# A change to a kernel

A Trainium2 kernel in raw Bass. Each change is traced through the code before it is run; then its result is given, and at the end why.

## The inputs

From the reference program:

~~~python
D_MODEL = 1024
BATCH = 1
SEQ = 1024
DEPTH = 1
MIX_WIDTH = D_MODEL
POOL_WINDOWS = (2, 4, 8, 16)
N_POOL_GROUPS = 4
POOL_WIDTH = D_MODEL // 4
POOL_GROUP = POOL_WIDTH // N_POOL_GROUPS
CONV_WIDTH = D_MODEL // 4
CONV_HEADS = 4
CONV_K = 3
HEAD_DIM = 64
N_Q_HEADS = (D_MODEL // 2) // HEAD_DIM
N_KV_HEADS = 2
GQA_GROUP = N_Q_HEADS // N_KV_HEADS
Q_WIDTH = N_Q_HEADS * HEAD_DIM
KV_WIDTH = N_KV_HEADS * HEAD_DIM
WINDOW = 128
BLOCK = 128
IN_SIZES = (POOL_WIDTH, CONV_WIDTH, CONV_WIDTH, CONV_WIDTH, Q_WIDTH, KV_WIDTH, KV_WIDTH)
IN_WIDTH = POOL_WIDTH + 3 * CONV_WIDTH + Q_WIDTH + 2 * KV_WIDTH
D_FF = 2816
EPS = 1e-6
NEG_INF = -1e30
kernel_name = "hybrid_pool_conv_swa_sink_block"
_drawn_inputs = setup_inputs
def setup_inputs(seed: int = 0) -> dict:
    key = jax.random.key(seed)
    ks = jax.random.split(key, 16)
    f32 = jnp.float32
    def nrm(k, shape, scale):
        return jax.random.normal(k, shape, f32) * scale
    def gain(k, width):
        return 1.0 + 0.1 * jax.random.normal(k, (DEPTH, width), f32)
    return {
        "x": nrm(ks[0], (BATCH, SEQ, D_MODEL), 1.0),
        "norm_mix_pre": gain(ks[1], D_MODEL),
        "w_in": nrm(ks[2], (DEPTH, D_MODEL, IN_WIDTH), D_MODEL ** -0.5),
        "pool_w": nrm(ks[3], (DEPTH, N_POOL_GROUPS, POOL_GROUP, POOL_GROUP), POOL_GROUP ** -0.5),
        "pool_scale": gain(ks[4], POOL_WIDTH),
        "conv_w": nrm(ks[5], (DEPTH, CONV_K, CONV_WIDTH), CONV_K ** -0.5),
        "attn_sinks": nrm(ks[6], (DEPTH, N_Q_HEADS), 0.5),
        "w_o": nrm(ks[7], (DEPTH, MIX_WIDTH, D_MODEL), MIX_WIDTH ** -0.5),
        "norm_mix_post": gain(ks[8], D_MODEL),
        "norm_ffn_pre": gain(ks[9], D_MODEL),
        "ffn_w_up": nrm(ks[10], (DEPTH, D_MODEL, 2 * D_FF), D_MODEL ** -0.5),
        "ffn_conv_w": nrm(ks[11], (DEPTH, CONV_K, 2 * D_FF), CONV_K ** -0.5),
        "ffn_conv_b": nrm(ks[12], (DEPTH, 2 * D_FF), 0.02),
        "ffn_w_down": nrm(ks[13], (DEPTH, D_FF, D_MODEL), D_FF ** -0.5),
        "norm_ffn_post": gain(ks[14], D_MODEL),
    }
def setup_inputs(seed=0):
    import zlib
    import numpy as np
    out = dict(_drawn_inputs(seed))
    spreads = {}
    factors = {'attn_sinks': 8.0, 'ffn_conv_b': 3.532}
    for name, (base, spread) in spreads.items():
        noise = np.random.default_rng([zlib.crc32(name.encode()), seed]).standard_normal(out[name].shape)
        drawn = base * np.exp(spread * noise) if base else spread * noise
        out[name] = __import__('jax').numpy.asarray(drawn.astype(out[name].dtype))
    for name, factor in factors.items():
        out[name] = (out[name] * factor).astype(out[name].dtype)
    return out
~~~

## The kernel

This version passes the check below. Parts that the changes do not touch are left out, as marked.

~~~python
from contextlib import ExitStack
import concourse.bass as bass
import numpy as np
from concourse import mybir
F32 = mybir.dt.float32
F32R = mybir.dt.float32r
U32 = mybir.dt.uint32
ALU = mybir.AluOpType
ACT = mybir.ActivationFunctionType
AX = mybir.AxisListType
P = 128
SEQ = 1024
DM = 1024
KD = DM // P
NT = SEQ // P
HALF = 512
IN_W = 1792
NIN = IN_W // P
DFF = 2816
NF = DFF // P
# ... lines 21 to 27 left out
RAW = 4
SPLIT = 2
W_O0 = NIN
UP0 = W_O0 + KD
# ... lines 32 to 39 left out
PLAIN = 1
SEVEN = NF - PLAIN
# ... lines 42 to 46 left out
DOWN_RING = 6
LEAD = 2
TAIL = 4
RING = 6
ENTRY_LAST = (4, 5, 6, 7)
def build(nc, consts, x, norm_mix_pre, w_in, pool_w, pool_scale, conv_w, attn_sinks, w_o,
# ... lines 53 to 65 left out
    w_up_v = ffn_w_up[0].rearrange("(k p) c -> p k c", p=P)
    NC = consts.shape[1]
    ctx = ExitStack()
    with ctx:
        def alloc(stack, name, shape, dt=F32):
            return stack.enter_context(nc.sbuf_tensor(name, shape, dt))
        def sem(name):
            return ctx.enter_context(nc.semaphore(name))
# ... lines 74 to 137 left out
        xb2.close()
        xc = ExitStack()
        gain_b = alloc(xc, "gain_b", [P, DM])
        mhi_even = alloc(xc, "mhi_even", [P, KD, P], F32R)
        xres = alloc(xc, "xres", [P, DM])
        mlo_even = alloc(xc, "mlo_even", [P, KD, P], F32R)
        x2b = alloc(xc, "x2b", [P, 2, DM])
        mhi_odd = alloc(xc, "mhi_odd", [P, KD, P], F32R)
        mlo_odd = alloc(xc, "mlo_odd", [P, KD, P], F32R)
        hrow_c = alloc(xc, "hrow_c", [P, DM])
        mhi, mlo = (mhi_even, mhi_odd), (mlo_even, mlo_odd)
        xc.close()
        x1.close()
        x2_ = ExitStack()
        r_hi = [alloc(x2_, f"r_hi{i}", [P, 4, 4, P], F32R) for i in range(4)]
        r_lo = [alloc(x2_, f"r_lo{i}", [P, 4, 4, P], F32R) for i in range(4)]
        w2hi = alloc(x2_, "w2hi", [P, 2, DM], F32R)
        w2lo = alloc(x2_, "w2lo", [P, 2, DM], F32R)
        w_sums = alloc(x2_, "w_sums", [P, 4, HALF])
# ... lines 157 to 162 stand in the diff
        x2a.close()
        x3_ = ExitStack()
        dhi = alloc(x3_, "dhi", [P, 2, DM], F32R)
        dlo = alloc(x3_, "dlo", [P, 2, DM], F32R)
        x3_.close()
        r_raw = {0: wraw[:, 0:2, :].rearrange("p s (h c) -> p (s h) c", h=2),
                 2: wraw[:, 2:4, :].rearrange("p s (h c) -> p (s h) c", h=2),
                 1: r_full[1][:, :, :], 3: r_full[3][:, :, :]}
        act_sum = cst[:, 0:HALF]
        v_chan = pool_d[:, 1, :]
        ps = ctx.enter_context(nc.psum_tensor("ps", [P, 8, HALF], F32))
        def banks(b, n=2):
            return ps[:, b:b + n, :].rearrange("p b c -> p (b c)")
# ... lines 176 to 181 left out
        def pool_sc(i):
            return par_a[:, 4 * NF + i:4 * NF + i + 1]
        def conv_tap(j, c):
            at = 4 * NF + 2 + 2 * j + c
            return par_a[:, at:at + 1]
        def ffn_tap(j, f):
            return par_b[:, bass.ds(f, 1)] if j == 2 else par_a[:, bass.ds(2 * NF * j + f, 1)]
        def ffn_bias(f):
            return par_b[:, bass.ds(2 * NF + f, 1)]
# ... lines 191 to 198 left out
        landed = [sem(f"w_landed{i}") for i in range(RAW)]
# ... lines 200 to 204 left out
        w_copied = sem("down_weight_blocks_copied")
        w_summed = sem("down_weight_blocks_added")
# ... lines 207 to 212 stand in the diff
        par_turned = sem("params_transposed")
        par_ok = sem("params_ready")
# ... lines 215 to 218 left out
        hrow_ready = sem("hrow_ready")
        turned = sem("hrow_transposed")
        ht_rounded = sem("ht_rounded")
        ht_split = sem("ht_split")
# ... lines 223 to 250 left out
        wo_done = sem("wo_done")
        wo_norm = sem("wo_normed")
        x2_ready = sem("x2_ready")
        up_done = sem("up_done")
        neg_ready = sem("neg_bias_ready")
        quartered = sem("h2_quarters_added")
        r_taken = sem("h2_differences_taken_from_psum")
        r_made = sem("h2_differences_made")
        r_rounded = sem("h2_differences_rounded")
        r_split = sem("h2_differences_split")
        summed = sem("weight_sums_made")
        u_rounded = sem("weight_entries_rounded")
        u_split = sem("weight_entries_split")
        seven_done = sem("seven_products_done")
# ... lines 265 to 297 left out
        def buffer_saved(engine, p):
            engine.wait_ge(act_saved[p % 2], saved(p))
            if p >= HK:
                engine.wait_ge(act_added[p % 2], added(p))
        def sum_saved_of(engine, p):
            if p < HK:
                engine.wait_ge(sum_saved, 48 * (p + 1))
            else:
                engine.wait_ge(sum_added, 16 * (p + 1 - HK))
        def step_place(s, lo):
            at = s % DOWN_RING
            return (((w2lo if lo else w2hi), (wlo if lo else whi), (dlo if lo else dhi))[at // 2])[:, at % 2, :]
        def step_raw(s):
# ... lines 311 to 316 stand in the diff
            return hi[:, tiles, ks, :]
        def entry(q, i, lo):
            at = (4 * q + i) % RING
            if at < 2:
                return (w2lo if lo else w2hi)[:, at, :].rearrange("p (h c) -> p h c", h=2)
            if at < 4:
                return (wlo if lo else whi)[:, at - 2, :].rearrange("p (h c) -> p h c", h=2)
# ... lines 324 to 329 stand in the diff
            b = 4 * (pair % 2)
            return b, b + 1, b + 2, b + 3
        @block.sync
        def _(sp):
            def buffer_free(n):
                if not isinstance(n, int) or n >= RAW:
                    sp.wait_ge(w_split, n - RAW + 1)
            def load_in(n):
                c = IN_ORDER[n]
                buffer_free(n)
                sp.dma_start(wraw[:, n % RAW, :].rearrange("p (k c) -> p k c", k=KD),
                             w_in_v[:, :, c * P:(c + 1) * P]).then_inc(landed[n % RAW], 16)
            def load_wo(k):
                n = W_O0 + k
                buffer_free(n)
                sp.dma_start(wraw[:, n % RAW, :], w_o[0, k * P:(k + 1) * P, :])\
                  .then_inc(landed[n % RAW], 16)
            def load_up(n, slot, pair, val):
                buffer_free(n)
                sp.dma_start(wraw[:, slot, :].rearrange("p (k c) -> p k c", k=KD),
                             w_up_v[:, :, bass.ds(pair * P + val * DFF, P)])\
                  .then_inc(landed[slot], 16)
            def load_step(s):
                i, k = divmod(s, HK)
                if s < RAW:
                    sp.wait_ge(u_split, 4 * (SEVEN - 2 + s // 2) + 4)
                else:
                    sp.wait_ge(d_split, s - RAW + 1)
# ... lines 358 to 360 left out
                if s == HK:
                    for p in (NF - 2, NF - 1):
                        sp.wait_ge(act_saved[p % 2], saved(p))
                if s == 2 * HK:
                    for p in (NF - 2, NF - 1):
# ... lines 366 to 378 left out
                raw = step_raw(s)
                sp.dma_start(wraw[:, raw, 0:HALF], act_src).then_inc(down_landed[raw], 16)
                sp.dma_start(wraw[:, raw, HALF:], w_src).then_inc(down_landed[raw], 16)
# ... lines 382 to 391 stand in the diff
                                 w_up_v[:, :, p * P + val * DFF:(p + 1) * P + val * DFF])\
                      .then_inc(landed[up_slot(n)], 16)
# ... lines 394 to 404 left out
            def load_x(t):
                if t >= 3:
                    sp.wait_ge(hrow_ready, t - 2)
# ... lines 408 to 411 left out
            sp.dma_start(gain_a[:, :], norm_mix_pre.broadcast_to([P, DM])).then_inc(gain_in, 16)
# ... lines 413 to 421 left out
            sp.dma_start(par_rows[0:4 * NF, 0, :], taps[0:4 * NF, :]).then_inc(params_in, 16)
# ... lines 423 to 426 left out
            sp.dma_start(par_rows[0:2 * NF, 1, :], taps[4 * NF:6 * NF, :])\
              .then_inc(params_in, 16)
            sp.dma_start(par_rows[2 * NF:4 * NF, 1, :],
                         ffn_conv_b[0].rearrange("(f p) -> f p", p=P)).then_inc(params_in, 16)
            sp.dma_start(sinks[:, :], attn_sinks.broadcast_to([P, NH])).then_inc(params_in, 16)
            for n in range(RAW, 6):
                load_in(n)
            sp.wait_ge(hrow_ready, NT)
            sp.dma_start(gain_a[:, :], norm_mix_post.broadcast_to([P, DM]))\
# ... lines 436 to 438 left out
            for k in range(KD):
# ... lines 440 to 443 left out
            sp.dma_start(gain_b[:, :], norm_ffn_pre.broadcast_to([P, DM]))\
              .then_inc(gains_mix_in, 16)
            sp.dma_start(xres[:, :], x_d[0:P, :]).then_inc(xres_in, 16)
# ... lines 447 to 452 stand in the diff
                if t < NT - 1:
                    sp.dma_start(xres[:, :], x_d[(t + 1) * P:(t + 2) * P, :])\
                      .then_inc(xres_in, 16)
# ... lines 456 to 462 stand in the diff
            for s in range(RAW):
                load_step(s)
            save_act(NF - 3)
            save_act(NF - 2)
            for s in range(RAW, 2 * RAW):
                load_step(s)
            save_act(NF - 1)
            for s in range(2 * RAW, STEPS):
# ... lines 471 to 491 left out
        def _(pool):
# ... lines 493 to 509 left out
            pool.wait_ge(ht_split, NT)
# ... lines 511 to 524 left out
            def whole_quarter(i, out):
                hi, lo = (block_of(h, i).rearrange("p t k c -> p t (k c)") for h in (h2hi, h2lo))
                pool.tensor_tensor(r_full[out][:, :, :], hi, lo, ALU.add).then_inc(quartered, 1)
            def sum_weights(q):
                pair = PLAIN + q
# ... lines 530 to 536 stand in the diff
                                   raw[:, 2:3, :].broadcast_to([P, 2, HALF]), ALU.add)\
                    .then_inc(summed, 1)
                pool.wait_ge(summed, 3 * q + 1)
                pool.tensor_tensor(w_sums[:, 2, :], w_sums[:, 1, :], raw[:, 0, :], ALU.add)\
                    .then_inc(summed, 1)
                pool.wait_ge(summed, 3 * q + 2)
# ... lines 543 to 553 stand in the diff
                pool.wait_ge(act_ready, p + 1)
                pool.wait_ge(act_saved[k % 2], saved(k))
                pool.wait_ge(sum_saved, 48 * (k + 1))
                for i in (7, 6):
                    pool.dma_start(r_dram[i][rows, :], yv[:, j, HALF:], accum_op=ALU.add)\
                        .then_inc(act_added[j], 16)
                pool.wait_ge(sum_ready, p + 1)
# ... lines 561 to 566 stand in the diff
                                   max_dma_last_dim=4 * HALF).then_inc(w_summed, 16)
                if PLAIN + q - 2 >= HK:
                    add_act(PLAIN + q - 2)
            add_act(NF - 2)
            add_act(NF - 1)
            for t in range(4):
                root(3 * NT + t, 3 * NT + 1 + t)
            for t in range(4):
# ... lines 575 to 580 left out
                pool.tensor_scalar(meansq[:, i:i + 1], sumsq[:, i:i + 1], 1.0 / DM, EPS,
# ... lines 582 to 586 left out
        def _(act):
            def round_weight(base, q, hi, slot):
                n = base + RAW * q
                act.wait_ge(landed[base % RAW], 16 * (base // RAW + 1 + q))
# ... lines 591 to 603 left out
            def round_h(i, hi):
                act.wait_ge(turned, i + 1)
                if NT <= i < NT + 4:
                    act.wait_ge(w_split, W_O0 + KD)
                    act.activation(r_raw[0][:, i - NT, :], ps[:, turn_banks(i)[0], :], ACT.Copy)
                elif i >= NT + 4:
                    act.wait_ge(w_split, UP0 + 2)
                    act.activation(r_raw[2][:, i - NT - 4, :], ps[:, turn_banks(i)[0], :], ACT.Copy)
                act.activation(hi[:, i % NT, :, :].rearrange("p k c -> p (k c)"),
                               banks(*turn_banks(i)), ACT.Copy).then_inc(ht_rounded, 1)
# ... lines 614 to 631 left out
            src = take(0)
# ... lines 633 to 637 left out
            act.activation(v_chan, take(1), ACT.Copy).then_inc(v_ready, 1)
            round_ring(3)
            def round_q(j):
                src = take(use_of[2 + j])
# ... lines 642 to 664 left out
            def copy_attended(u):
                act.wait_ge(pv_done, u + 1)
                b, kv = UNIT[u]
                act.activation(mix_att[:, b, kv, 0:2, :].rearrange("p k c -> p (k c)"),
                               ps[:, 7, 0:2 * P], ACT.Copy).then_inc(pv_out, 1)
            def copy_pooled(i):
                act.wait_ge(pool_mixed, i + 1)
                act.activation(mix_pc[:, :, i, :], banks(4).rearrange("p (t c) -> p t c", t=NT),
                               ACT.Copy, scale=pool_sc(i)).then_inc(pool_out, 1)
            def evacuate(s):
                if s < 0:
                    round_q(3)
                elif s < 2:
# ... lines 678 to 681 left out
                    act.activation(pool_u[:, PAD:], take(7 + s), ACT.Copy).then_inc(pool_in, 1)
                elif s % 3 == 2:
# ... lines 684 to 687 left out
                    act.activation(gate_y[:, :], take(7 + s), ACT.Copy).then_inc(gate_in, 1)
            def start_conv(c):
                act.wait_ge(conv_v, c + 1)
                act.activation(gate_y[:, :], conv_in[:, :], ACT.Copy,
                               scale=conv_tap(2, c)).then_inc(conv_y, 1)
            act.wait_ge(par_ok, 3)
            for u in range(UNITS):
# ... lines 695 to 707 left out
                    copy_pooled(POOL_SLOT.index(u))
                if u == 8:
# ... lines 710 to 715 stand in the diff
                act.activation(mhi[t % 2][:, 0:4, :], mix_pc[:, t, :, :], ACT.Copy)
                act.activation(mhi[t % 2][:, 4:8, :].rearrange("p (v k) c -> p v (k c)", v=2),
                               mix_att[:, t, :, 0:2, :].rearrange("p v k c -> p v (k c)"),
                               ACT.Copy).then_inc(mix_rounded, 1)
# ... lines 720 to 734 left out
            for k in range(4, KD):
                round_wo(k)
            act.wait_ge(mix_conv, 3)
            for t in range(NT):
                src = wo_bank(t)
                act.wait_ge(wo_done, t + 1)
                if t >= 2:
                    act.wait_ge(x2_saved[t % 2], 16 * (t // 2))
                act.activation(x2b[:, t % 2, :], banks(src), ACT.Square,
# ... lines 744 to 749 left out
                act.activation(hrow_c[:, :], x2b[:, t % 2, :], ACT.Square,
                               accum_out=sumsq[:, NT + 2 * t + 1:NT + 2 * t + 2])\
# ... lines 752 to 757 stand in the diff
                if val == 0:
                    act.activation(yg[:, p % 2, :], banks(4 * (p % 2)), ACT.Identity,
                                   bias=ffn_bias(p), scale=ffn_tap(2, p)).then_inc(yg_started, 1)
                else:
                    act.activation(yv[:, p % 2, :], banks(4 * (p % 2) + 2), ACT.Identity,
                                   bias=ffn_bias(p + NF), scale=ffn_tap(2, p + NF))\
                       .then_inc(yv_started, 1)
            def start_silu(p):
                act.wait_ge(up_freed, 2 * p + 1)
# ... lines 767 to 796 stand in the diff
                act.wait_ge(seven_done, 7 * q + which + 1)
                if which == 0 and pair >= 2:
# ... lines 799 to 803 left out
                act.activation(out, ps[:, (v0, g1, v0)[which], :], ACT.Copy).then_inc(kept, 1)
            def start_gate(q):
                pair = PLAIN + q
                act.wait_ge(seven_done, 7 * q + 6)
# ... lines 808 to 810 left out
            def start_value(q):
                pair = PLAIN + q
                act.wait_ge(seven_done, 7 * q + 7)
                act.wait_ge(folded, 3 * q + 3)
                act.activation(yv[:, pair % 2, :], banks(4 * (pair % 2) + 2), ACT.Identity,
                               bias=neg_bias[:, pair:pair + 1], scale=ffn_tap(2, pair + NF))\
                   .then_inc(yv_started, 1)
            def round_step(s):
                i = s // HK
                before = s - DOWN_RING
                if s < 2:
                    act.wait_ge(seven_done, 7 * (SEVEN - 2) + 6 + s)
                elif s < 4:
                    act.wait_ge(seven_done, 7 * (SEVEN - 1) + 2 + s)
                elif s < DOWN_RING:
                    act.wait_ge(seven_done, 7 * SEVEN)
                elif before % HK >= HK - LEAD:
                    act.wait_ge(bank_done, 4 * (before // HK + 1))
                else:
                    act.wait_ge(step_done, (HK - LEAD) * (before // HK) + before % HK + 1)
                act.wait_ge(down_landed[step_raw(s)], 32 * (s // RAW + 1))
                hi, raw = step_place(s, False), wraw[:, step_raw(s), :]
                if i == NEGATED:
                    act.activation(hi[:, 0:HALF], raw[:, 0:HALF], ACT.Copy, scale=-1.0)
                    act.activation(hi[:, HALF:], raw[:, HALF:], ACT.Copy).then_inc(d_rounded, 1)
                else:
                    act.activation(hi, raw, ACT.Copy).then_inc(d_rounded, 1)
            def copy_product(i, t):
                out = {0: ffb[:, t, 0:HALF], 1: ffa[:, t, 0:HALF], 3: ffa[:, t, HALF:]}[i]
                act.wait_ge(bank_done, 4 * i + t + 1)
                act.activation(out, ps[:, t, :], ACT.Copy).then_inc(part_copied, 1)
            def square(src, total, seen):
                if seen > 0:
                    act.wait_ge(squared, 3 * NT + seen)
# ... lines 845 to 875 stand in the diff
                        round_step(s)
                start_gate(q)
            start_value(SEVEN - 1)
            start_silu(NF - 1)
# ... lines 880 to 895 left out
        def _(dve):
# ... lines 897 to 901 left out
            def low_weight(base, q, hi, lo, slot):
                n = base + RAW * q
                dve.wait_ge(w_rounded, n + 1)
                dve.tensor_tensor(lo[:, slot, :], wraw[:, base % RAW, :], hi[:, slot, :],
                                  ALU.subtract).then_inc(w_split, 1)
            def low_ring(n):
                r = n if n < W_O0 else n - KD
                low_weight(n, 0, whi, wlo, r % SPLIT)
            def norm_x(t):
# ... lines 911 to 913 left out
                dve.scalar_tensor_tensor(hrow_a[:, t % 2, :], xin[:, t % 3, :], rstd[:, t:t + 1],
                                         gain_a[:, :], ALU.mult, ALU.mult)\
                   .then_inc(hrow_ready, 1)
            def low_h(i, hi, lo):
                dve.wait_ge(ht_rounded, i + 1)
                flat = "p k c -> p (k c)"
                dve.tensor_tensor(lo[:, i % NT, :, :].rearrange(flat), banks(*turn_banks(i)),
                                  hi[:, i % NT, :, :].rearrange(flat), ALU.subtract)\
                   .then_inc(ht_split, 1)
# ... lines 923 to 929 stand in the diff
            norm_x(1)
            low_ring(0)
# ... lines 932 to 946 left out
            src = take(0)
# ... lines 948 to 958 left out
            dve.tensor_copy(par_a[:, :], ps[:, 6, 0:4 * NF + 8]).then_inc(par_ok, 1)
            dve.tensor_copy(par_b[:, :], ps[:, 7, 0:4 * NF]).then_inc(par_ok, 1)
# ... lines 961 to 965 left out
            def low_q(j):
                src = take(use_of[2 + j])
# ... lines 968 to 1034 left out
            def pool_means(i):
# ... lines 1036 to 1044 left out
                dve.tensor_tensor(pool_d[:, i, 0:PAD], pool_d[:, i, 0:PAD],
                                  pool_u[:, PAD:2 * PAD], ALU.subtract).then_inc(pool_ready, 1)
# ... lines 1047 to 1066 left out
            def mixer_work(u):
# ... lines 1068 to 1075 left out
                elif s == 0:
                    pool_means(0)
                elif s == 1:
                    longer_sums()
                elif s % 3 == 0 and s > 0:
                    conv_taps((s - 2) // 3)
            for u in range(UNITS):
# ... lines 1083 to 1092 left out
                if 4 <= u < 9:
                    norm_probs(u)
# ... lines 1095 to 1100 stand in the diff
                dve.wait_ge(mix_rounded, t + 1)
                dve.tensor_tensor(mlo[t % 2][:, 0:4, :], mix_pc[:, t, :, :],
                                  mhi[t % 2][:, 0:4, :], ALU.subtract)
                parts = [m[t % 2][:, 4:8, :].rearrange("p (v k) c -> p v (k c)", v=2)
                         for m in (mlo, mhi)]
                dve.tensor_tensor(parts[0], mix_att[:, t, :, 0:2, :]
                                  .rearrange("p v k c -> p v (k c)"), parts[1], ALU.subtract)\
# ... lines 1108 to 1118 left out
            for k in range(1, KD):
                low_wo(k)
            dve.wait_ge(gains_mix_in, 32)
            for t in range(NT):
# ... lines 1123 to 1136 left out
                dve.wait_ge(rstd_ready, i + 2)
                dve.scalar_tensor_tensor(hrow_c[:, :], rows, rstd[:, i + 1:i + 2], gain_b[:, :],
# ... lines 1139 to 1144 stand in the diff
                                                   y[:, 1:], ALU.mult, ALU.add))
                dve.scalar_tensor_tensor(y[:, 2:], src[:, :SEQ - 2], ffn_tap(0, f), y[:, 2:],
                                         ALU.mult, ALU.add).then_inc(up_freed, 1)
            def low_step(s):
                dve.wait_ge(d_rounded, s + 1)
                hi, lo, raw = step_place(s, False), step_place(s, True), wraw[:, step_raw(s), :]
                if s // HK == NEGATED:
                    dve.scalar_tensor_tensor(lo[:, 0:HALF], raw[:, 0:HALF], -1.0, hi[:, 0:HALF],
                                             ALU.mult, ALU.subtract)
                    dve.tensor_tensor(lo[:, HALF:], raw[:, HALF:], hi[:, HALF:], ALU.subtract)\
                       .then_inc(d_split, 1)
                else:
                    dve.tensor_tensor(lo, raw, hi, ALU.subtract).then_inc(d_split, 1)
# ... lines 1158 to 1160 left out
            def value_taps(p):
                dve.wait_ge(yv_started, p + 1)
                add_taps(yv[:, p % 2, :], banks(4 * (p % 2) + 2), p + NF)
            def gate_value(p, sign):
# ... lines 1165 to 1177 left out
                if p >= 1:
                    sum_saved_of(dve, p - 1)
# ... lines 1180 to 1202 stand in the diff
                dve.wait_ge(seven_done, 7 * q + 4 + which)
                dve.wait_ge(kept, 3 * q + 1 + which)
# ... lines 1205 to 1225 stand in the diff
                if q >= 1:
# ... lines 1227 to 1236 stand in the diff
                    fold(q, 0)
                    low_entry(q + 1, 2)
                    fold(q, 1)
                    low_entry(q + 1, 3)
                else:
                    fold(q, 0)
                    low_step(0)
                    low_step(1)
# ... lines 1245 to 1251 stand in the diff
            def add_product(i, t):
                left, right = ffb[:, t, 0:HALF], ffb[:, t, HALF:]
# ... lines 1254 to 1257 left out
                elif i == 4:
                    dve.wait_ge(part_added, 4 + 2 * t)
                    dve.scalar_tensor_tensor(right, ps[:, t, :], -1.0, right, ALU.mult, ALU.subtract)\
# ... lines 1261 to 1263 left out
                    dve.scalar_tensor_tensor(ps[:, 4 + t, :], right, -1.0, ffa[:, t, HALF:],
                                             ALU.mult, ALU.subtract).then_inc(part_added, 1)
# ... lines 1266 to 1299 left out
        def _(pe):
# ... lines 1301 to 1305 left out
            def turn(i, rows):
                pe.wait_ge(hrow_ready, i + 1)
# ... lines 1308 to 1312 left out
            def turn_x(t):
                if t >= 2:
                    pe.wait_ge(ht_split, t - 1)
# ... lines 1316 to 1338 left out
            for pair in range(NT // 2):
                tiles = slice(2 * pair, 2 * pair + 2)
                pe.wait_ge(ht_split, 2 * pair + 2)
# ... lines 1342 to 1353 left out
            pe.transpose(ps[:, 7, 0:4 * NF], par_rows[0:4 * NF, 1, :],
                         ident[0:4 * NF, 0:4 * NF]).then_inc(par_turned, 1)
# ... lines 1356 to 1456 left out
            def first_two_tiles():
# ... lines 1458 to 1467 left out
                for t in range(2):
                    for k in range(KD // 2, KD):
# ... lines 1470 to 1472 left out
                    last.then_inc(wo_done, 1)
            def out_project(t, ks):
# ... lines 1475 to 1478 left out
                if ks[-1] == KD - 1:
                    last.then_inc(wo_done, 1)
            def turn_x2(t):
                if t == 0:
                    pe.wait_ge(conv_v, 2)
                elif t == 1:
                    pe.wait_ge(pv_out, UNITS)
# ... lines 1486 to 1492 stand in the diff
            turn_x2(0)
            out_project(2, range(4, KD))
            turn_x2(1)
            for t in range(3, NT):
                out_project(t, range(KD))
                turn_x2(t - 1)
            def up(i, c, ks=range(KD)):
                return channels(2 * (i % 4) + c, i % 2, h2hi, h2lo, half_of(c), ks)
            pe.wait_ge(wo_norm, NT - 1)
            pe.wait_ge(ht_split, NT + 4)
            pe.wait_ge(w_split, UP0 + 1)
# ... lines 1504 to 1510 stand in the diff
            pe.wait_ge(ht_split, 2 * NT)
            up(0, 1).then_inc(up_done, 1)
            up(1, 1).then_inc(up_done, 1)
            def seventh(q, s, i, half, hi, lo, bank, fresh):
                pe.wait_ge(u_split, 4 * q + i + 1)
                w_hi, w_lo = entry(q, i, False), entry(q, i, True)
                acc = ps[:, bank, :].rearrange("p (t c) -> p t c", t=4)
                for k in range(4):
                    w = slice(k * P, (k + 1) * P)
                    last = product(acc, w_hi[:, half, w], w_lo[:, half, w], hi[:, :, k, :],
                                   lo[:, :, k, :], fresh and k == 0, k == 3, True)
                last.then_inc(seven_done, 1)
            for q in range(SEVEN):
# ... lines 1524 to 1535 stand in the diff
                pe.wait_ge(kept, 3 * q + 1)
                seventh(q, 3, 2, 0, r_hi[1], r_lo[1], v0, False)
                seventh(q, 4, 0, 1, block_of(h2hi, 1), block_of(h2lo, 1), g0, True)
                pe.wait_ge(kept, 3 * q + 3)
                seventh(q, 5, 1, 0, r_hi[2], r_lo[2], v0, False)
                seventh(q, 6, 2, 1, block_of(h2hi, 2), block_of(h2lo, 2), g1, False)
                if q == 0:
                    pe.wait_ge(r_split, 4)
                pe.wait_ge(folded, 3 * q + 2)
                seventh(q, 7, 3, 0, r_hi[3], r_lo[3], v0, False)
            def down_free(i, t):
                if i in (0, 2) and t == 0:
                    pe.wait_ge(up_freed, 2 * NF - (i == 0) * 2)
                elif i in (1, 3, 4):
                    pe.wait_ge(part_copied, {1: 0, 3: 4, 4: 8}[i] + t + 1)
                elif i == 5:
                    pe.wait_ge(part_added, 4 + 2 * t + 1)
                elif i == 6:
                    pe.wait_ge(part_added, 4 + 2 * t + 2)
            for i, (_, bank, fresh) in enumerate(DOWN_PRODUCTS):
# ... lines 1556 to 1558 left out
                for ks in groups:
                    for t in range(4):
# ... lines 1561 to 1563 left out
                        for k in ks:
# ... lines 1565 to 1567 left out
                            hi, lo = step_place(s, False), step_place(s, True)
# ... lines 1569 to 1600 left out
~~~

## The check

Each version is built for the chip and then run in the instruction-level simulator with its race detector on. The run must end, and the outputs must be finite and agree with the reference within bounds. A version can fail by a data race, a semaphore race, a deadlock, NaN or inf, wrong values, a read of memory that it has not written, or a refusal by the build. The simulator fills memory that was never written with NaN and refuses most reads of bytes that still belong to an earlier tile.

## Change 1, to the kernel above

~~~diff
--- before.py
+++ after.py
@@ -157,6 +157,10 @@
         yg = alloc(x2_, "yg", [P, 2, SEQ])
         yv = alloc(x2_, "yv", [P, 2, SEQ])
         x2_.close()
+        x2w = ExitStack()
+        alloc(x2w, "under_w_second", [P, 3 * 4 * HALF])
+        w_second = alloc(x2w, "w_second", [P, 2, DM])
+        x2w.close()
         x2a = ExitStack()
         alloc(x2a, "under_r_made", [P, 4 * 4 * HALF])
         r_full = [alloc(x2a, f"r_full{i}", [P, 4, HALF]) for i in range(4)]
@@ -207,6 +211,7 @@
         down_landed = [sem(f"down_landed{i}") for i in range(RAW)]
         x2_in = [sem(f"x2_in{i}") for i in range(4)]
         out_saved = [sem(f"out_saved{i}") for i in range(4)]
+        second_in = sem("second_pair_landed")
         w_rounded = sem("w_rounded")
         w_split = sem("w_split")
         set_ = sem("small_consts_set")
@@ -311,6 +316,12 @@
             return (DOWN0 + s + 2) % RAW
         def up_slot(n):
             return n % RAW if n < UP0 + 2 else (n + 2) % RAW
+        def up_landed(engine, n):
+            pair = (n - UP0) // 2
+            if pair == 1:
+                engine.wait_ge(second_in, 32)
+            else:
+                engine.wait_ge(landed[up_slot(n)], 16 * (n // RAW + 1 - (pair % 2)))
         def block_of(hi, i):
             tiles, ks = ((slice(0, 4), slice(0, 4)), (slice(0, 4), slice(4, 8)),
                          (slice(4, 8), slice(4, 8)))[i]
@@ -324,6 +335,8 @@
             t = 4 + 2 * (at - 4)
             return (h2lo if lo else h2hi)[:, t:t + 2, 0:4, :].rearrange("p t k c -> p t (k c)")
         def raw_blocks(pair):
+            if pair == 1:
+                return w_second[:, :, :].rearrange("p s (h c) -> p (s h) c", h=2)
             s = up_slot(UP0 + 2 * pair)
             return wraw[:, s:s + 2, :].rearrange("p s (h c) -> p (s h) c", h=2)
         def pair_banks(pair):
@@ -382,10 +395,11 @@
             def load_pair(p):
                 for val in range(2):
                     n = UP0 + 2 * p + val
-                    if p <= 2:
-                        sp.wait_ge(r_split, p)
-                        if p == 2:
-                            sp.wait_ge(r_made, 1)
+                    if p == 2:
+                        sp.wait_ge(r_split, 1)
+                        sp.wait_ge(r_made, 1)
+                    elif p == 3:
+                        sp.wait_ge(r_split, 2)
                     else:
                         sp.wait_ge(u_split, 4 * (p - 2 - PLAIN) + 4)
                     sp.dma_start(wraw[:, up_slot(n), :].rearrange("p (k c) -> p k c", k=KD),
@@ -447,6 +461,12 @@
             for n in range(UP0, UP0 + 2):
                 load_up(n, n % RAW, (n - UP0) // 2, (n - UP0) % 2)
             for t in range(NT):
+                if t == NT - 1:
+                    sp.wait_ge(wo_done, NT)
+                    for val in range(2):
+                        sp.dma_start(w_second[:, val, :].rearrange("p (k c) -> p k c", k=KD),
+                                     w_up_v[:, :, P + val * DFF:2 * P + val * DFF])\
+                          .then_inc(second_in, 16)
                 sp.wait_ge(x2_ready, t + 1)
                 sp.dma_start(x2_dram[t * P:(t + 1) * P, :], x2b[:, t % 2, :])\
                   .then_inc(x2_saved[t % 2], 16)
@@ -456,7 +476,7 @@
             sp.wait_ge(hrow_ready, 2 * NT)
             sp.dma_start(gain_a[:, :], norm_ffn_post.broadcast_to([P, DM]))\
               .then_inc(gain_out_in, 16)
-            for p in range(1, NF):
+            for p in range(2, NF):
                 load_pair(p)
                 if p >= 3:
                     save_act(p - 3)
@@ -530,7 +550,7 @@
                 raw = raw_blocks(pair)
                 for val in range(2):
                     n = UP0 + 2 * pair + val
-                    pool.wait_ge(landed[up_slot(n)], 16 * (n // RAW + 1))
+                    up_landed(pool, n)
                 if q >= 1:
                     pool.wait_ge(u_split, 4 * q - 1)
                 pool.tensor_tensor(w_sums[:, 0:2, :], raw[:, 0:4:3, :],
@@ -543,11 +563,9 @@
                 pool.tensor_tensor(w_sums[:, 3, :], w_sums[:, 2, :], raw[:, 1, :], ALU.add)\
                     .then_inc(summed, 1)
             pool.wait_ge(wo_done, NT)
+            pool.wait_ge(hrow_ready, 2 * NT)
             for q in x2_saved:
                 pool.wait_ge(q, 16 * NT // 2)
-            whole_quarter(1, 3)
-            pool.wait_ge(ht_split, 2 * NT)
-            whole_quarter(2, 1)
             def add_act(p):
                 k, j = p - HK, p % 2
                 rows = slice(k * P, (k + 1) * P)
@@ -561,6 +579,10 @@
                 pool.dma_start(r_dram[4][rows, :], act_sum, accum_op=ALU.add).then_inc(sum_added, 16)
             for q in range(SEVEN):
                 sum_weights(q)
+                if q == 0:
+                    pool.wait_ge(ht_split, 2 * NT)
+                    whole_quarter(2, 1)
+                    whole_quarter(1, 3)
                 if q == 5:
                     pool.wait_ge(w_summed, 48)
                     pool.dma_start(s_dram[4][:, :], s_dram[2][:, :], accum_op=ALU.add,
@@ -710,6 +732,24 @@
                     evacuate(2)
             def round_wo(k):
                 round_weight(W_O0 + k, 0, wo_hi, k)
+            def round_entry(q, i):
+                pair = PLAIN + q
+                before = 4 * q + i - RING
+                if before >= 0:
+                    act.wait_ge(seven_done, 7 * (before // 4) + ENTRY_LAST[before % 4])
+                elif (4 * q + i) % RING >= 2:
+                    act.wait_ge(up_done, 2 * PLAIN)
+                if i in (0, 3):
+                    n = UP0 + 2 * pair + (i == 3)
+                    up_landed(act, n)
+                    raw = raw_blocks(pair)
+                    src = raw[:, 0:2, :] if i == 0 else raw[:, 3:4, :]
+                else:
+                    act.wait_ge(summed, 3 * q + (1 if i == 1 else 3))
+                    src = w_sums[:, 0:2, :] if i == 1 else w_sums[:, 2:4, :]
+                out = entry(q, i, False)
+                act.activation(out[:, 0:1, :] if i == 3 else out, src, ACT.Copy)\
+                   .then_inc(u_rounded, 1)
             def round_mix(t):
                 if t >= 2:
                     act.wait_ge(wo_done, t - 1)
@@ -752,6 +792,8 @@
                    .then_inc(squared, 1)
                 if t in (3, 4):
                     round_ring(UP0 + t - 3)
+            act.wait_ge(hrow_ready, 2 * NT)
+            round_entry(0, 0)
             round_h(2 * NT - 1, h2hi)
             def start_plain(p, val):
                 act.wait_ge(up_done, 2 * p + val + 1)
@@ -767,30 +809,12 @@
                 act.activation(yg[:, p % 2, :], yg[:, p % 2, :], ACT.Silu).then_inc(silu_done, 1)
             def round_difference(i):
                 if i in (0, 2):
-                    act.wait_ge(r_taken, 4)
+                    act.wait_ge(r_taken, 8)
                 else:
                     act.wait_ge(r_made, 1 + i // 2)
                 act.activation(r_hi[i][:, :, :, :].rearrange("p t k c -> p (t k c)"),
                                r_raw[i].rearrange("p t c -> p (t c)"),
                                ACT.Copy).then_inc(r_rounded, 1)
-            def round_entry(q, i):
-                pair = PLAIN + q
-                before = 4 * q + i - RING
-                if before >= 0:
-                    act.wait_ge(seven_done, 7 * (before // 4) + ENTRY_LAST[before % 4])
-                elif (4 * q + i) % RING >= 2:
-                    act.wait_ge(up_done, 2 * PLAIN)
-                if i in (0, 3):
-                    n = UP0 + 2 * pair + (i == 3)
-                    act.wait_ge(landed[up_slot(n)], 16 * (n // RAW + 1))
-                    raw = raw_blocks(pair)
-                    src = raw[:, 0:2, :] if i == 0 else raw[:, 3:4, :]
-                else:
-                    act.wait_ge(summed, 3 * q + (1 if i == 1 else 3))
-                    src = w_sums[:, 0:2, :] if i == 1 else w_sums[:, 2:4, :]
-                out = entry(q, i, False)
-                act.activation(out[:, 0:1, :] if i == 3 else out, src, ACT.Copy)\
-                   .then_inc(u_rounded, 1)
             def keep(q, which):
                 pair = PLAIN + q
                 g0, g1, v0, v1 = pair_banks(pair)
@@ -845,31 +869,33 @@
                 act.activation(src[1], src[0], ACT.Square, accum_out=total).then_inc(squared, 1)
             for q in x2_saved:
                 act.wait_ge(q, 16 * NT // 2)
+            round_entry(0, 1)
             act.wait_ge(neg_ready, 1)
+            round_difference(0)
             round_difference(2)
-            round_difference(0)
             start_plain(0, 0)
-            round_entry(0, 0)
             round_difference(1)
-            for i in range(1, 4):
-                round_entry(0, i)
-            round_difference(3)
+            round_entry(0, 2)
+            round_entry(0, 3)
             keep(0, 0)
             start_plain(0, 1)
             keep(0, 1)
+            act.wait_ge(u_split, 4)
+            round_difference(3)
             keep(0, 2)
+            round_entry(1, 0)
+            round_entry(1, 1)
             start_silu(0)
             for q in range(SEVEN):
                 if q >= 1:
                     start_value(q - 1)
                     start_silu(PLAIN + q - 1)
-                if q + 1 < SEVEN:
-                    round_entry(q + 1, 0)
-                if q >= 1:
+                    if q + 1 < SEVEN:
+                        round_entry(q + 1, 0)
                     for which in range(3):
                         keep(q, which)
                 if q + 1 < SEVEN:
-                    for i in range(1, 4):
+                    for i in range(1 if q else 2, 4):
                         round_entry(q + 1, i)
                 else:
                     for s in range(4):
@@ -923,7 +949,7 @@
                 if i >= NT + 4:
                     t, b = i - NT - 4, turn_banks(i)[0]
                     dve.tensor_tensor(r_raw[0][:, t, :], r_raw[0][:, t, :], ps[:, b, :],
-                                      ALU.subtract)
+                                      ALU.subtract).then_inc(r_taken, 1)
                     dve.tensor_tensor(r_raw[2][:, t, :], ps[:, b + 1, :], r_raw[2][:, t, :],
                                       ALU.subtract).then_inc(r_taken, 1)
             norm_x(0)
@@ -1095,6 +1121,18 @@
                 mixer_work(u)
                 if u in (0, 1, 3) or u >= 9:
                     norm_probs(u)
+            def low_entry(q, i):
+                dve.wait_ge(u_rounded, 4 * q + i + 1)
+                hi, lo = entry(q, i, False), entry(q, i, True)
+                raw = raw_blocks(PLAIN + q)
+                if i == 0:
+                    src = raw[:, 0:2, :]
+                elif i == 3:
+                    src, hi, lo = raw[:, 3:4, :], hi[:, 0:1, :], lo[:, 0:1, :]
+                else:
+                    dve.wait_ge(summed, 3 * q + (1 if i == 1 else 3))
+                    src = w_sums[:, 2 * i - 2:2 * i, :]
+                dve.tensor_tensor(lo, src, hi, ALU.subtract).then_inc(u_split, 1)
             def low_wo(k):
                 low_weight(W_O0 + k, 0, wo_hi, wo_lo, k)
             def low_mix(t):
@@ -1139,6 +1177,7 @@
                                          ALU.mult, ALU.mult).then_inc(hrow_ready, 1)
                 if t in (3, 4):
                     low_ring(UP0 + t - 3)
+            low_entry(0, 0)
             low_h(2 * NT - 1, h2hi, h2lo)
             def add_taps(y, src, f):
                 finish_step(dve.scalar_tensor_tensor(y[:, 1:], src[:, :SEQ - 1], ffn_tap(1, f),
@@ -1180,23 +1219,11 @@
                 dve.tensor_tensor(act_sum, y[:, far], y[:, near],
                                   ALU.add if p < HK else ALU.subtract).then_inc(sum_ready, 1)
             def low_difference(i):
-                dve.wait_ge(r_rounded, {2: 1, 0: 2, 1: 3, 3: 4}[i])
+                dve.wait_ge(r_rounded, {0: 1, 2: 2, 1: 3, 3: 4}[i])
                 dve.tensor_tensor(r_lo[i][:, :, :, :].rearrange("p t k c -> p (t k c)"),
                                   r_raw[i].rearrange("p t c -> p (t c)"),
                                   r_hi[i][:, :, :, :].rearrange("p t k c -> p (t k c)"),
                                   ALU.subtract).then_inc(r_split, 1)
-            def low_entry(q, i):
-                dve.wait_ge(u_rounded, 4 * q + i + 1)
-                hi, lo = entry(q, i, False), entry(q, i, True)
-                raw = raw_blocks(PLAIN + q)
-                if i == 0:
-                    src = raw[:, 0:2, :]
-                elif i == 3:
-                    src, hi, lo = raw[:, 3:4, :], hi[:, 0:1, :], lo[:, 0:1, :]
-                else:
-                    dve.wait_ge(summed, 3 * q + (1 if i == 1 else 3))
-                    src = w_sums[:, 2 * i - 2:2 * i, :]
-                dve.tensor_tensor(lo, src, hi, ALU.subtract).then_inc(u_split, 1)
             def fold(q, which):
                 pair = PLAIN + q
                 g0, g1, v0, v1 = pair_banks(pair)
@@ -1205,21 +1232,25 @@
                 part = (yg[:, pair % 2, 0:HALF], yg[:, pair % 2, HALF:], yv[:, pair % 2, 0:HALF])[which]
                 dve.tensor_tensor(ps[:, (g0, v1, g1)[which], :], ps[:, (g0, v0, g1)[which], :], part,
                                   ALU.add).then_inc(folded, 1)
-            low_difference(2)
+            low_entry(0, 1)
             low_difference(0)
-            dve.wait_ge(quartered, 2)
+            dve.wait_ge(quartered, 1)
             dve.scalar_tensor_tensor(r_raw[1], r_raw[0], -1.0, r_raw[1], ALU.mult, ALU.subtract)\
                .then_inc(r_made, 1)
+            low_difference(2)
+            low_difference(1)
+            low_entry(0, 2)
             dve.wait_ge(r_made, 1)
+            dve.wait_ge(quartered, 2)
             dve.scalar_tensor_tensor(r_raw[3], r_raw[1], -1.0, r_raw[3], ALU.mult, ALU.subtract)\
                .then_inc(r_made, 1)
-            low_entry(0, 0)
-            low_difference(1)
-            low_entry(0, 1)
-            low_entry(0, 2)
             low_entry(0, 3)
             low_difference(3)
             gate_taps(0)
+            fold(0, 0)
+            fold(0, 1)
+            low_entry(1, 0)
+            low_entry(1, 1)
             value_taps(0)
             gate_value(0, 1.0)
             for q in range(SEVEN):
@@ -1227,10 +1258,9 @@
                     value_taps(PLAIN + q - 1)
                     gate_value(PLAIN + q - 1, -1.0)
                 if q == 0:
-                    fold(q, 0)
-                    fold(q, 1)
-                    for i in range(4):
-                        low_entry(q + 1, i)
+                    fold(0, 2)
+                    low_entry(1, 2)
+                    low_entry(1, 3)
                 elif q + 1 < SEVEN:
                     low_entry(q + 1, 0)
                     low_entry(q + 1, 1)
@@ -1245,7 +1275,8 @@
                     fold(q, 1)
                     low_step(2)
                     low_step(3)
-                fold(q, 2)
+                if q:
+                    fold(q, 2)
                 gate_taps(PLAIN + q)
             value_taps(NF - 1)
             gate_value(NF - 1, -1.0)
@@ -1486,7 +1517,7 @@
                 else:
                     pe.wait_ge(ht_split, NT + t - 1)
                 if t >= 6:
-                    pe.wait_ge(r_taken, t - 5)
+                    pe.wait_ge(r_taken, 2 * (t - 5))
                 turn(NT + t, hrow_c[:, :])
             first_two_tiles()
             out_project(2, range(0, 4))
@@ -1504,7 +1535,7 @@
             up(0, 0)
             pe.wait_ge(ht_split, 2 * NT - 1)
             pe.wait_ge(w_split, UP0 + 2)
-            pe.wait_ge(r_taken, 3)
+            pe.wait_ge(r_taken, 5)
             up(1, 0, range(0, 2))
             turn_x2(NT - 1)
             up(1, 0, range(2, KD))
@@ -1524,12 +1555,12 @@
                 pair = PLAIN + q
                 g0, g1, v0, v1 = pair_banks(pair)
                 if q == 0:
-                    pe.wait_ge(r_taken, 4)
+                    pe.wait_ge(r_taken, 8)
                 else:
                     pe.wait_ge(up_freed, 2 * pair - 2)
                 seventh(q, 1, 0, 0, block_of(h2hi, 0), block_of(h2lo, 0), v0, True)
                 if q == 0:
-                    pe.wait_ge(r_split, 2)
+                    pe.wait_ge(r_split, 1)
                 seventh(q, 2, 1, 1, r_hi[0], r_lo[0], g1, True)
                 if q == 0:
                     pe.wait_ge(r_split, 3)
~~~

### Trace

**Step 1. Hunks, in order.**
- Alloc: `x2w` skips 3*4*512*4 = 24 KiB, then `w_second` of 8 KiB.
- New semaphore `second_in`.
- `up_landed`, `raw_blocks`: pair 1 reads `w_second`, other pairs read `wraw`.
- `load_pair`: pair 2 waits `r_split` 1 and `r_made` 1; pair 3 waits `r_split` 2.
- SP loop: at t = 7, wait `wo_done` 8, then load `w_second`; the later load loop starts at 2.
- Pool: waits `hrow_ready` 16; both `whole_quarter` calls move after `sum_weights(0)`, in the order (2,1), (1,3).
- ACT: `round_entry` defined earlier; entry (0,0) precedes `round_h(15)`; `round_difference` order 0, 2, 1, 3; `r_taken` threshold 8; pair 2 entries hoisted.
- DVE: `r_taken` counted twice per tile; `low_entry` defined earlier; differences, entries and folds reordered.
- PE: `r_taken` thresholds 2*(t-5), 5, 8; `r_split` 1 ahead of the second product.

**Step 2. Where do the overlays lie?** `x2_.close()` is followed by `x2w = ExitStack()` and its close, then `x2a = ExitStack()` and its close. All three stacks start at one base. From that base `r_hi[i]` is at 8i KiB, `r_lo[i]` at 32+8i, `w2hi` at 64, `w2lo` at 72, `w_sums` at 80, `yg` at 88, `yv` at 96. `under_r_made` is 4*4*512*4 = 32 KiB, so `r_full[i]` lies at 32+8i KiB, which is exactly `r_lo[i]`. `w_second` is at 24 to 32 KiB, exactly `r_hi[3]`.

**Step 3. Is `w_second` free when it is loaded?** Counting `xc` from its own start gives `gain_b` 0, `mhi_even` 4, `xres` 8, `mlo_even` 12, `x2b` 16 to 24, `mhi_odd` 24, `mlo_odd` 28, `hrow_c` 32. Whether `x1` holds anything below `xc` is in left-out lines. If it does not, `w_second` covers the odd mixer pair, last read by the projection of tile 7, and `sp.wait_ge(wo_done, NT)` closes it. SP cannot stall itself there: `xres` for tile 7 was issued in iteration 6.

**Step 4. Is `w_second` free when `r_hi[3]` is written?** ACT waits `u_split` 4 before `round_difference(3)`. That count includes `low_entry(0, 2)`, which waits `summed` 3, so Pool's last read `raw[:, 1, :]` is over, as are ACT's and DVE's reads. The order holds.

**Step 5. Landed counts.** UP0 = 22. Slots 0 to 3 have each had 6 loads through n = 23. Pair 2, n = 26, slot 0: 16*(6+1-0) = 112, the seventh load. Pair 3, n = 28, slot 2: 16*(7+1-1) = 112, also seventh, because pair 1 no longer uses that slot. Pair 4, n = 30: 128, eighth. Pair 21, n = 64, slot 2: 16*(17-1) = 256, sixteenth: six earlier loads plus pairs 3, 5, ..., 21 make 16. `second_in` gets two increments of 16 and is waited at 32.

**Step 6. Reuse of `wraw`.** Slots 0 and 1 hold `r_raw[0]`. Its readers are `round_difference(0)`, `low_difference(0)` (`r_split` 1) and the first combination (`r_made` 1); pair 2 waits for both counts. Slots 2 and 3 hold `r_raw[2]`, whose last reader is `low_difference(2)`, now second, matching `r_split` 2. Pair 4 waits `u_split` 8, after all entries of pair 2.

**Step 7. `r_taken`.** It now gets two increments for each of four tiles, 8 in all. `turn_x2(6)` waits 2 and `turn_x2(7)` waits 4. ACT, with `r_rounded` order 0, 2, 1, 3, matches `{0: 1, 2: 2, 1: 3, 3: 4}`.

**Step 8. Can the reordered queues block?** ACT reaches `round_entry(0, 2)` after `up_done` 2 and `summed` 3, neither needing a seventh product. `keep(0, 0)` needs product 1, `keep(0, 1)` product 2 with `r_split` 1, and `keep(0, 2)` product 3 with `r_split` 3. ACT's wait on `u_split` 4 needs DVE to pass `r_made` 2 and `low_entry(0, 3)`, whose ACT halves were issued earlier. `low_difference(3)` waits `r_rounded` 4, which follows `keep(0, 1)`. `fold(0, 0)` needs `seven_done` 4, `fold(0, 1)` 5 with `kept` 2, and product 7 needs `folded` 2. No cycle appears. Pool's sum for pair 2 needs `u_split` 3 and a load gated by `r_split` 1 and `r_made` 1; it advances.

**Step 9. Does moving `low_difference(1)` preserve its source?** The old DVE order makes `r_raw[1]`, then makes `r_raw[3]` from it, and only later runs `low_difference(1)`. The new order is: first combination into `r_raw[1]`, `low_difference(2)`, `low_difference(1)`, `low_entry(0, 2)`, then
`dve.scalar_tensor_tensor(r_raw[3], r_raw[1], -1.0, r_raw[3], ALU.mult, ALU.subtract)`.
`low_difference(1)` writes `r_lo[1]` with `r_raw[1] - r_hi[1]`. By step 2 `r_lo[1]` and `r_raw[1] = r_full[1]` are the same 8 KiB at 40 to 48 KiB, both flattened to 2048 elements in the same order. This was an in-place split, harmless only as the last use of the full value. Now the second combination reads the rounding residue in place of the full difference.

**Step 10. Does any wait or rewrite restore it?** Between the two instructions nothing writes `r_full[1]`; `whole_quarter(2, 1)` ran before `quartered` 1. The waits `r_made` 1 and `quartered` 2 give no protection. Both accesses are on DVE with `low_entry(0, 2)` and its waits between them, so this is no race: the residue is ordered, finite data. `r_raw[3]` becomes about minus the whole quarter, missing the `-r_raw[1]` term of ordinary size. `r_hi[3]` and `r_lo[3]` carry that into product 7 (`seventh(q, 7, 3, 0, r_hi[3], r_lo[3], v0, False)`) of all 21 pairs.

**Step 11. Remaining places.** Entries (1,0) and (1,1) use ring places 4 and 5, `h2hi` tiles 4 to 7, channels 0 to 3. `block_of` never reads that part, and `up_done` 2 closes the plain use. Entry (0,0) lands in `w2hi`, 64 KiB up, clear of `hrow_c` on the layout of step 3. `tensor_tensor` operands keep their kinds and shapes.

**Step 12. Weighing.** The semaphore accounting holds and no deadlock shows. The certain fault, on every schedule, is the overwritten `r_raw[1]`: one of seven product operands is wrong for nearly the whole feed-forward layer, far beyond rounding. Hidden `x1` contents leave a small chance of an earlier race on `w_second`. The forecast is finite but wrong output.

Verdict before the run: it gives wrong values (chance of passing: 4 in 100).

### Result

The version failed with a data race.

~~~text
RaceCondition: Single-core race (core 0)
READ(r_full1) without proper synchronization with prior op WRITE(r_lo1) which is DVE instruction #286, but this READ is only synchronized with DVE instructions through #284.
Prior Instruction I-2939 : DVE TensorTensor wait:S[h2_differences_rounded]>=3 out=[dt.float32r@r_lo1_set:[[2048, 128], [1, 2048]]] in=[dt.float32@r_full1_set:[[2048, 128], [1, 2048]], dt.float32r@r_hi1_set:[[2048, 128], [1, 2048]]] op=AluOpType.subtract  update:S[h2_differences_split]++1
Current Instruction I-2945 : DVE TensorScalarPtr wait:S[h2_quarters_added]>=2 out=[dt.float32@r_full3_set:[[2048, 128], [1, 2048]]] in=[dt.float32@r_full1_set:[[2048, 128], [1, 2048]], -1, dt.float32@r_full3_set:[[2048, 128], [1, 2048]]] op0=AluOpType.mult reverse0=False op1=AluOpType.subtract reverse1=False apply_transpose=False is_tensor_scalar_addr=False is_scalar_tensor_tensor=True is_tensor_tensor_scan=False negate_second_output=False  update:S[h2_differences_made]++1
Prior Instruction Traceback:
  File 
~~~

## Trying a fix

Steps 9 and 10 found this overwrite, but step 10 wrongly ruled out a race: the READ of r_full1 in I-2945 is synchronized only through DVE #284, while low_difference(1), #286, wrote r_lo1 there. That call must follow the second combination; no other printed split has this slip.

~~~diff
--- before.py
+++ after.py
@@ -1239,5 +1239,4 @@
                .then_inc(r_made, 1)
             low_difference(2)
-            low_difference(1)
             low_entry(0, 2)
             dve.wait_ge(r_made, 1)
@@ -1246,4 +1245,5 @@
                .then_inc(r_made, 1)
             low_entry(0, 3)
+            low_difference(1)
             low_difference(3)
             gate_taps(0)
~~~

The second combination now reads the full `r_raw[1]`, and the in-place split follows it with one operation between, as in the passing kernel. `r_split` still counts 0, 2, 1, 3, so its thresholds stand. `quartered` 2 and ACT's `u_split` 4 depend on no third difference, so no cycle arises. The remaining risk is a fault hidden behind the first, likeliest in the early writes over overlays whose earlier contents are left out. Chance of passing: 83 in 100.

The patched version passed the check.

The run confirms that the moved split leaves no reported race and that the outputs agree; the patched version was not run on a chip. The patch cures the fault: the second combination reads the full difference. It takes back one move of the change: `low_difference(1)`, and with it product 3 through `r_split` 3, again follows `quartered` 2, as in the passing kernel. Storing `r_raw[1]` outside `r_lo[1]` is another place to mend. The reordering's other hunks were not tested alone.

## Why change 1 failed

The rule comes from the message: a DVE read of bytes that an earlier DVE instruction wrote needs a wait that covers the write or an explicit drain, even on one queue. Before the change both combinations were issued ahead of `low_difference(1)`, so the read came first.

A chip would give wrong values. The Trainium skill's VectorE page reports that one intervening DVE op removed the stale read, and `low_entry(0, 2)` stands between. Correct ordering still delivers the residue, so the values are wrong (not run).

The trace in hindsight. Step 9 found the exact overlap and the exact pair of instructions. Step 10 took queue order plus an intervening instruction as synchronization, without asking which wait observes the write. The printed waits answer that: `low_entry(0, 2)` waits for `u_rounded` and `summed`, and the combination waits for `r_made` 1 and `quartered` 2, while `low_difference(1)` increments only `r_split`. The kernel also guards such a same-engine dependence itself: `dve.wait_ge(r_made, 1)` stands before the second combination, on a value DVE made. The VectorE page says that the DRAIN does not make a same-engine read-after-write safe.

Step 12 inherited the error and ranked wrong values first, although the detector stops earlier. Its possible `w_second` race is unchanged in the patched version and was not reported there.

To carry over. When reordering puts a write, such as an in-place split, before a read of the same bytes that used to come first, name the semaphore wait or the explicit drain that covers that write even when both instructions are on DVE. If neither exists, the race is reported before the wrong values can be compared. A wait alone would order the read without restoring the value, so the read has to come first or the bytes have to be separate.
